# Rescheduling of weight-split and residual work on the vector and scalar engines around the attention loop and before the feed-forward stage

A Trainium2 kernel in raw Bass, reviewed for correctness before it was run.

## The reference

~~~python
import jax, jax.numpy as jnp
from jax import lax
import numpy as np
D_MODEL = 1024
BATCH = 1
SEQ = 256
DEPTH = 4
CHUNK = 64
N_MIXERS = 3
HEAD_DIM = 64
N_HEADS = D_MODEL // HEAD_DIM
FOX_BLOCK = 128
B_LEFT_CHUNKS = 8
REL_CLIP = 128
C_KV_HEADS = N_HEADS // 8
C_GROUP = N_HEADS // C_KV_HEADS
C_WINDOW = 128
C_LEFT_CHUNKS = C_WINDOW // CHUNK - 1
ROPE_THETA = 10000.0
D_FF = 2816
CONV_WIDTH = 3
PLE_DIM = 256
EPS = 1e-6
FORGET_BIAS = 4.0
N_A = (DEPTH + 2) // 3
N_B = (DEPTH + 1) // 3
N_C = DEPTH // 3
kernel_name = "hybrid_streaming_fox_relpos_swa_convffn"
def rms_norm(x, g):
    xf = x.astype(jnp.float32)
    y = xf * lax.rsqrt(jnp.mean(xf * xf, axis=-1, keepdims=True) + EPS)
    return (y * g.astype(jnp.float32)).astype(x.dtype)
def rope(x):
    S = x.shape[1]
    half = HEAD_DIM // 2
    inv = ROPE_THETA ** (-jnp.arange(half, dtype=jnp.float32) / half)
    ang = jnp.arange(S, dtype=jnp.float32)[:, None] * inv[None, :]
    cos = jnp.cos(ang)[None, :, None, :]
    sin = jnp.sin(ang)[None, :, None, :]
    xf = x.astype(jnp.float32)
    x1, x2 = xf[..., :half], xf[..., half:]
    return jnp.concatenate([x1 * cos - x2 * sin, x2 * cos + x1 * sin], axis=-1).astype(x.dtype)
def chunk_band(x, n_prev):
    B, S, H, Dh = x.shape
    nc = S // CHUNK
    xp = jnp.pad(x, ((0, 0), (n_prev * CHUNK, 0), (0, 0), (0, 0)))
    xc = xp.reshape(B, nc + n_prev, CHUNK, H, Dh)
    band = jnp.stack([xc[:, w:w + nc] for w in range(n_prev + 1)], axis=2)
    return band.reshape(B, nc, (n_prev + 1) * CHUNK, H, Dh)
def band_valid(nc, n_prev):
    c_idx = jnp.arange(nc)[:, None]
    w = jnp.arange((n_prev + 1) * CHUNK)[None, :] // CHUNK
    return c_idx - n_prev + w >= 0
def fox_mixer(h, w_in, b_f, qn, kn):
    B, S, D = h.shape
    proj = h @ w_in
    q = rms_norm(proj[..., :D].reshape(B, S, N_HEADS, HEAD_DIM), qn)
    k = rms_norm(proj[..., D:2 * D].reshape(B, S, N_HEADS, HEAD_DIM), kn)
    v = proj[..., 2 * D:3 * D].reshape(B, S, N_HEADS, HEAD_DIM)
    log_f = jax.nn.log_sigmoid((proj[..., 3 * D:] + b_f).astype(jnp.float32))
    cum = jnp.cumsum(log_f, axis=1).transpose(0, 2, 1)
    scale = HEAD_DIM ** -0.5
    outs = []
    for start in range(0, S, FOX_BLOCK):
        end = start + FOX_BLOCK
        s = jnp.einsum('bqhd,bkhd->bhqk', q[:, start:end], k[:, :end]).astype(jnp.float32) * scale
        s = s + cum[:, :, start:end, None] - cum[:, :, None, :end]
        mask = (start + jnp.arange(FOX_BLOCK))[:, None] >= jnp.arange(end)[None, :]
        s = jnp.where(mask, s, -jnp.inf)
        pr = jax.nn.softmax(s, axis=-1).astype(v.dtype)
        outs.append(jnp.einsum('bhqk,bkhd->bqhd', pr, v[:, :end]))
    return jnp.concatenate(outs, axis=1).reshape(B, S, D)
def chunk_relpos_mixer(h, w_in, rel_bias, qn, kn):
    B, S, D = h.shape
    nc = S // CHUNK
    L = (B_LEFT_CHUNKS + 1) * CHUNK
    proj = h @ w_in
    q = rms_norm(proj[..., :D].reshape(B, S, N_HEADS, HEAD_DIM), qn)
    k = rms_norm(proj[..., D:2 * D].reshape(B, S, N_HEADS, HEAD_DIM), kn)
    v = proj[..., 2 * D:].reshape(B, S, N_HEADS, HEAD_DIM)
    qc = q.reshape(B, nc, CHUNK, N_HEADS, HEAD_DIM)
    kb = chunk_band(k, B_LEFT_CHUNKS)
    vb = chunk_band(v, B_LEFT_CHUNKS)
    s = jnp.einsum('bcqhd,bckhd->bchqk', qc, kb).astype(jnp.float32) * (HEAD_DIM ** -0.5)
    rel = B_LEFT_CHUNKS * CHUNK + jnp.arange(CHUNK)[:, None] - jnp.arange(L)[None, :]
    idx = jnp.clip(rel, -REL_CLIP, REL_CLIP) + REL_CLIP
    bias = rel_bias[idx].astype(jnp.float32).transpose(2, 0, 1)
    s = s + bias[None, None]
    valid = band_valid(nc, B_LEFT_CHUNKS)
    s = jnp.where(valid[None, :, None, None, :], s, -jnp.inf)
    pr = jax.nn.softmax(s, axis=-1).astype(vb.dtype)
    return jnp.einsum('bchqk,bckhd->bcqhd', pr, vb).reshape(B, S, D)
def swa_sink_mixer(h, w_in, sinks, qn, kn):
    B, S, D = h.shape
    nc = S // CHUNK
    kvd = C_KV_HEADS * HEAD_DIM
    proj = h @ w_in
    q = rope(rms_norm(proj[..., :D].reshape(B, S, N_HEADS, HEAD_DIM), qn))
    k = rope(rms_norm(proj[..., D:D + kvd].reshape(B, S, C_KV_HEADS, HEAD_DIM), kn))
    v = proj[..., D + kvd:].reshape(B, S, C_KV_HEADS, HEAD_DIM)
    qc = q.reshape(B, nc, CHUNK, C_KV_HEADS, C_GROUP, HEAD_DIM)
    kb = chunk_band(k, C_LEFT_CHUNKS)
    vb = chunk_band(v, C_LEFT_CHUNKS)
    s = jnp.einsum('bcqngd,bcknd->bcngqk', qc, kb).astype(jnp.float32) * (HEAD_DIM ** -0.5)
    valid = band_valid(nc, C_LEFT_CHUNKS)
    s = jnp.where(valid[None, :, None, None, None, :], s, -jnp.inf)
    sink = jnp.broadcast_to(
        sinks.astype(jnp.float32).reshape(C_KV_HEADS, C_GROUP)[None, None, :, :, None, None],
        s.shape[:-1] + (1,))
    pr = jax.nn.softmax(jnp.concatenate([s, sink], axis=-1), axis=-1)[..., :-1].astype(vb.dtype)
    return jnp.einsum('bcngqk,bcknd->bcqngd', pr, vb).reshape(B, S, D)
def conv_ffn(h, w_up, conv_w, conv_b, w_down):
    u = h @ w_up
    u = lax.conv_general_dilated(
        u, conv_w[:, None, :], window_strides=(1,), padding=[(CONV_WIDTH - 1, 0)],
        dimension_numbers=('NWC', 'WIO', 'NWC'), feature_group_count=2 * D_FF) + conv_b
    gate, up = u[..., :D_FF], u[..., D_FF:]
    return (jax.nn.silu(gate) * up) @ w_down
def setup_inputs(seed: int = 0) -> dict:
    key = jax.random.key(seed)
    ks = jax.random.split(key, 24)
    f32 = jnp.float32
    D = D_MODEL
    nrm = lambda k, shape, s: jax.random.normal(k, shape, f32) * s
    gain = lambda k, shape: 1.0 + 0.05 * jax.random.normal(k, shape, f32)
    c_cols = D + 2 * C_KV_HEADS * HEAD_DIM
    return {
        "x": nrm(ks[0], (BATCH, SEQ, D), 1.0),
        "p": nrm(ks[1], (DEPTH, BATCH, SEQ, PLE_DIM), 1.0),
        "attn_norm": gain(ks[2], (DEPTH, D)),
        "w_in_a": nrm(ks[3], (N_A, D, 3 * D + N_HEADS), D ** -0.5),
        "b_f": FORGET_BIAS + 0.5 * jax.random.normal(ks[4], (N_A, N_HEADS), f32),
        "qn_a": gain(ks[5], (N_A, HEAD_DIM)),
        "kn_a": gain(ks[6], (N_A, HEAD_DIM)),
        "w_in_b": nrm(ks[7], (N_B, D, 3 * D), D ** -0.5),
        "rel_bias": nrm(ks[8], (N_B, 2 * REL_CLIP + 1, N_HEADS), 0.5),
        "qn_b": gain(ks[9], (N_B, HEAD_DIM)),
        "kn_b": gain(ks[10], (N_B, HEAD_DIM)),
        "w_in_c": nrm(ks[11], (N_C, D, c_cols), D ** -0.5),
        "sinks": nrm(ks[12], (N_C, N_HEADS), 0.5),
        "qn_c": gain(ks[13], (N_C, HEAD_DIM)),
        "kn_c": gain(ks[14], (N_C, HEAD_DIM)),
        "w_o": nrm(ks[15], (DEPTH, D, D), D ** -0.5),
        "ffn_norm": gain(ks[16], (DEPTH, D)),
        "w_up": nrm(ks[17], (DEPTH, D, 2 * D_FF), D ** -0.5),
        "conv_w": nrm(ks[18], (DEPTH, CONV_WIDTH, 2 * D_FF), CONV_WIDTH ** -0.5),
        "conv_b": nrm(ks[19], (DEPTH, 2 * D_FF), 0.01),
        "w_down": nrm(ks[20], (DEPTH, D_FF, D), D_FF ** -0.5),
        "ple_norm": gain(ks[21], (DEPTH, D)),
        "w_ple_gate": nrm(ks[22], (DEPTH, D, D), D ** -0.5),
        "w_ple_proj": nrm(ks[23], (DEPTH, PLE_DIM, D), PLE_DIM ** -0.5),
    }
def reference(x, p, attn_norm, w_in_a, b_f, qn_a, kn_a, w_in_b, rel_bias, qn_b, kn_b,
              w_in_c, sinks, qn_c, kn_c, w_o, ffn_norm, w_up, conv_w, conv_b, w_down,
              ple_norm, w_ple_gate, w_ple_proj):
    for i in range(DEPTH):
        m, j = i % N_MIXERS, i // N_MIXERS
        h = rms_norm(x, attn_norm[i])
        if m == 0:
            o = fox_mixer(h, w_in_a[j], b_f[j], qn_a[j], kn_a[j])
        elif m == 1:
            o = chunk_relpos_mixer(h, w_in_b[j], rel_bias[j], qn_b[j], kn_b[j])
        else:
            o = swa_sink_mixer(h, w_in_c[j], sinks[j], qn_c[j], kn_c[j])
        x = x + o @ w_o[i]
        x = x + conv_ffn(rms_norm(x, ffn_norm[i]), w_up[i], conv_w[i], conv_b[i], w_down[i])
        gate = jax.nn.sigmoid(rms_norm(x, ple_norm[i]) @ w_ple_gate[i])
        x = x + gate * (p[i] @ w_ple_proj[i])
    return x
_drawn_inputs = setup_inputs
def setup_inputs(seed=0):
    import zlib
    import numpy as np
    out = dict(_drawn_inputs(seed))
    spreads = {}
    factors = {'qn_a': 3.612,
     'kn_a': 4.14,
     'qn_b': 8.0,
     'kn_b': 8.0,
     'sinks': 8.0,
     'qn_c': 8.0,
     'kn_c': 8.0,
     'conv_b': 4.768,
     'ple_norm': 3.917}
    for name, (base, spread) in spreads.items():
        noise = np.random.default_rng([zlib.crc32(name.encode()), seed]).standard_normal(out[name].shape)
        drawn = base * np.exp(spread * noise) if base else spread * noise
        out[name] = __import__('jax').numpy.asarray(drawn.astype(out[name].dtype))
    for name, factor in factors.items():
        out[name] = (out[name] * factor).astype(out[name].dtype)
    return out
~~~

## The kernel before

This version passed the check below.

Parts that the change does not touch are left out, as marked.

~~~python
from contextlib import ExitStack
import concourse.bass as bass
from concourse import mybir
import numpy as np
F32 = mybir.dt.float32
F32R = mybir.dt.float32r
ALU = mybir.AluOpType
ACT = mybir.ActivationFunctionType
AX = mybir.AxisListType
P = 128
D = 1024
SEQ = 256
DEPTH = 4
TT = SEQ // P
KC = D // P
HEADS = 16
HD = 64
D_FF = 2816
FC = D_FF // P
PLE = 256
EPS = 1e-6
CHUNK = 64
BIG = 1.0e30
FOX, REL, SWA = 0, 1, 2
MIXER = [i % 3 for i in range(DEPTH)]
UNIT = 2048
HALF = UNIT // 2
RING = 4
RAW = 4
IN_UNITS = {FOX: 12, REL: 12, SWA: 5}
ROW_UNITS = 4
DOWN_UNITS = FC // 2
DOWN_TAIL = 3
FIRST_IN, FIRST_O, FIRST_PLE, FIRST_UP, FIRST_DOWN, FIRST_GATE = [], [], [], [], [], []
_u = 0
for _m in MIXER:
    FIRST_IN.append(_u)
    FIRST_O.append(_u + IN_UNITS[_m])
    FIRST_PLE.append(FIRST_O[-1] + ROW_UNITS)
    FIRST_UP.append(FIRST_PLE[-1] + 1)
    FIRST_DOWN.append(FIRST_UP[-1] + FC)
    FIRST_GATE.append(FIRST_DOWN[-1] + DOWN_UNITS)
    _u = FIRST_GATE[-1] + ROW_UNITS
UNITS = _u
BLOCKS = {
    FOX: [("q", 0, 2), ("k", 0, 2), ("q", 1, 2), ("k", 1, 2), ("v", 0, 2), ("v", 1, 2)],
    REL: [("q", 0, 2), ("k", 0, 2), ("q", 1, 2), ("k", 1, 2), ("v", 0, 2), ("v", 1, 2)],
    SWA: [("kv", 0, 1), ("q", 0, 2), ("q", 1, 2)],
}
SEQUENCE = {m: [(0, 0), (1, 0), (0, 1), (1, 1)] + [(i, t) for i in range(2, len(b)) for t in range(TT)]
            for m, b in BLOCKS.items()}
FIRST_BLOCK = [sum(len(BLOCKS[m]) for m in MIXER[:i]) for i in range(DEPTH)]
ITEMS = {m: [s for s in SEQUENCE[m] if b[s[0]][0] != "v"] for m, b in BLOCKS.items()}
VS = {m: [s for s in SEQUENCE[m] if "v" in b[s[0]][0]] for m, b in BLOCKS.items()}
FIRST_ITEM = [sum(len(ITEMS[m]) for m in MIXER[:i]) for i in range(DEPTH)]
FIRST_V = [sum(len(VS[m]) for m in MIXER[:i]) for i in range(DEPTH)]
C_MASKF, C_MASKW, C_MASKB, C_SEL, C_COS, C_SIN, C_END = np.cumsum([0, SEQ, SEQ, 64, HEADS, 64, 128]).tolist()
S_GAIN, S_SINK, S_END = np.cumsum([0, DEPTH * 2 * HD, HEADS]).tolist()
CUM_LO = 32
PAIRS = HEADS // 2
LAG = {FOX: 1, REL: 1, SWA: 2}
EARLY_PIECES = {FOX: 8, REL: 8, SWA: 3}
STEP_PIECES = {FOX: {0: (8, 9), 1: (10, 11), 2: (12,), 3: (13,), 4: (14,), 5: (15,)}, SWA: {0: (3,)}}
STEP_PIECES[REL] = STEP_PIECES[FOX]
ITEMS_AFTER_PIECE = {FOX: {1: (2,), 3: (3,), 6: (4,), 7: (5,)}, SWA: {0: (2,), 1: (3,)}}
ITEMS_AFTER_PIECE[REL] = ITEMS_AFTER_PIECE[FOX]
STEP_ITEMS = {FOX: {1: (6, 7)}, REL: {1: (6, 7)}, SWA: {2: (4,), 3: (5,)}}
RSTD_ORDER = {FOX: range(8), REL: range(8), SWA: (0, 2, 1, 3, 4, 5)}
STEP_O = {FOX: {6: ((0, 0),), 7: ((1, 0),), 8: ((0, 1), (1, 1))},
          SWA: {6: ((0, 0),), 8: ((1, 0), (0, 1)), 9: ((1, 1),), 10: ((2, 0),)}}
STEP_O[REL] = STEP_O[FOX]
O_TAIL = {FOX: ((2, 0), (2, 1), (3, 0), (3, 1)), SWA: ((2, 1), (3, 0), (3, 1))}
O_TAIL[REL] = O_TAIL[FOX]
BEFORE_STEP_V = {FOX: {2: (1,)}, REL: {2: (1,)}, SWA: {}}
STEP_V = {FOX: {1: (0,), 4: (2,), 5: (3,)}, SWA: {}}
STEP_V[REL] = STEP_V[FOX]
STEP_SPLITS = {FOX: {1: (16,), 2: (17, 18), 3: (19,), 4: (20,), 5: (21,), 6: (22,), 7: (23,)},
               SWA: {3: (4,), 4: (5,), 5: (6,), 6: (7,), 7: (8,), 8: (9,)}}
STEP_SPLITS[REL] = STEP_SPLITS[FOX]
LAST_UNIT = [u for L in range(DEPTH) for u in (FIRST_PLE[L] - 1, FIRST_GATE[L] - 1, FIRST_GATE[L] + ROW_UNITS - 1)]
def last_block(m):
    return len(BLOCKS[m]) - 1
def item_heads(m, block):
    return 2 if BLOCKS[m][block][0] == "kv" else 8
def pieces(m):
    return [(i, g, t) for i in range(2, len(BLOCKS[m])) for g in range(BLOCKS[m][i][2]) for t in range(TT)]
class Chain:
    def __init__(self, engine, sem):
        self.engine, self.sem, self.n = engine, sem, 0
    def inc(self, ins):
        ins.then_inc(self.sem, 1)
        self.n += 1
    def wait(self):
        self.engine.wait_ge(self.sem, self.n)
def over_units(engine, first, count, body, peel=False):
    turns = count // RING
    def call(j, i):
        u = first + j
        half = lambda q: ((2 * u + q) % RAW, (2 * u + q) // RAW + 1 + (0 if i is None else i * (2 * RING // RAW)))
        body(u if i is None else i * RING + u, u % RING, half, j if i is None else i * RING + j)
    for j in range(RING if peel else 0):
        call(j, None)
    with engine.Fori(int(peel), turns) as i:
        for j in range(RING):
            call(j, i)
    for j in range(turns * RING, count):
        call(j, None)
def half_of(u):
    return lambda q: ((2 * u + q) % RAW, (2 * u + q) // RAW + 1)
def trunk(nc, weights, x_in, p_in, gains, gain0_in, smalls, gainT_in, bf_in, conv, wf_in, rel_in, ident_in, consts_in, out):
    with ExitStack() as ctx:
        sb = lambda name, shape, dt=F32, c=ctx: c.enter_context(nc.sbuf_tensor(name, shape, dt))
        sem = lambda name: ctx.enter_context(nc.semaphore(name))
        w_raw = sb("w_raw", [P, RAW, HALF])
        w_hi = sb("w_hi", [P, RING, UNIT], F32R)
        w_lo = sb("w_lo", [P, RING, UNIT], F32R)
        x = sb("x", [P, TT, D])
        tok = sb("tok", [P, TT, D])
        hT = sb("hT", [P, KC, 2, SEQ], F32R)
        hT_hi, hT_lo = hT[:, :, 0, :], hT[:, :, 1, :]
        gain = sb("gain", [P, D])
        ident = sb("ident", [P, P])
        consts = sb("consts", [P, C_END])
        small = sb("small", [P, S_END])
        nsink = sb("nsink", [P, HEADS])
        gainT = sb("gainT", [P, DEPTH, 2])
        gain0 = sb("gain0", [P, KC])
        conv_sb = sb("conv_sb", [P, DEPTH, FC, 8])
        wf_raw = sb("wf_raw", [P, 2, KC, HEADS])
        wf_hi = sb("wf_hi", [P, 2, KC, HEADS], F32R)
        wf_lo = sb("wf_lo", [P, 2, KC, HEADS], F32R)
        p_hi = sb("p_hi", [P, 2, SEQ], F32R)
        p_lo = sb("p_lo", [P, 2, SEQ], F32R)
        ssq = sb("ssq", [P, TT, 2])
        rstd = sb("rstd", [P, TT])
        hsum = sb("hsum", [P, 4, 8])
        hrstd = sb("hrstd", [P, 2, 8])
        neghalf = sb("neghalf", [P, 8])
        nmax = sb("nmax", [P, 2, HEADS])
        den = sb("den", [P, 2, HEADS])
        esink = sb("esink", [P, 2, HEADS])
        bf = sb("bf", [HEADS, 2])
        sel = sb("sel", [P, HEADS], F32R)
        cum = sb("cum", [P, SEQ], F32R)
        with ExitStack() as ffn:
            gT_hi = sb("gT_hi", [P, FC, SEQ], F32R, ffn)
            gT_lo = sb("gT_lo", [P, FC, SEQ], F32R, ffn)
            gate_c = sb("gate_c", [P, 2, SEQ], F32, ffn)
            up_c = sb("up_c", [P, 2, SEQ], F32, ffn)
            cross_c = sb("cross_c", [P, 2, SEQ], F32, ffn)
            both_c = sb("both_c", [P, 2, SEQ], F32, ffn)
            pp = sb("pp", [P, TT, D], F32, ffn)
        with ExitStack() as early:
            sb("unused", [P, 20 * SEQ], F32, early)
            p_late = sb("p_late", [P, 2, SEQ], F32, early)
        qT_hi = sb("qT_hi", [P, HEADS // 2, SEQ], F32R)
        qT_lo = sb("qT_lo", [P, HEADS // 2, SEQ], F32R)
        kT_hi = sb("kT_hi", [P, HEADS // 2, SEQ], F32R)
        kT_lo = sb("kT_lo", [P, HEADS // 2, SEQ], F32R)
        v_hi = sb("v_hi", [P, TT, D], F32R)
        v_lo = sb("v_lo", [P, TT, D], F32R)
        pT_hi = sb("pT_hi", [P, 2, 2, 3 * P], F32R)
        pT_lo = sb("pT_lo", [P, 2, 2, 3 * P], F32R)
        qn = sb("qn", [P, 3, 512])
        with ExitStack() as only_fox:
            fz = sb("fz", [HEADS, SEQ], F32, only_fox)
            fe = sb("fe", [HEADS, SEQ], F32, only_fox)
            fmin = sb("fmin", [HEADS, SEQ], F32, only_fox)
        with ExitStack() as only_swa:
            rope_c = sb("rope_c", [P, 512], F32, only_swa)
            rope_s = sb("rope_s", [P, 2, 512], F32, only_swa)
            qr = sb("qr", [P, TT, HEADS], F32, only_swa)
            rtab = sb("rtab", [P, 2, 2, TT, HD], F32, only_swa)
        with ExitStack() as only_rel:
            rel = sb("rel", [P, 2, 2, SEQ], F32, only_rel)
            p_end = sb("p_end", [P, 2, SEQ], F32, only_rel)
        def p_raw(L):
            return p_late[:] if MIXER[L] == SWA else p_end[:]
        tok_row = tok[:].rearrange("p t d -> p (t d)")
        SC = {FOX: 4, REL: 4, SWA: 6}
        sq = tok_row[:, 0:512]
        sc_tok = tok_row[:, 512:512 + 4 * 3 * P].rearrange("p (b n) -> p b n", b=4)
        sc_gain = gain[:, 0:2 * 3 * P].rearrange("p (b n) -> p b n", b=2)
        def sc(m, h):
            slot = h % SC[m]
            return sc_tok[:, slot, :] if slot < 4 else sc_gain[:, slot - 4, :]
        psum = ctx.enter_context(nc.psum_tensor("bank", [P, 8, 512], F32))
        bank = [psum[:, i, :] for i in range(8)]
# ... lines 189 to 349 left out
        def _(act):
# ... lines 351 to 432 left out
            for L in range(DEPTH):
# ... lines 434 to 558 left out
                for s in range(PAIRS + LAG[m] + 2):
# ... lines 560 to 589 left out
                    if s == PAIRS + 1:
                        split_next(FIRST_O[L])
                n1 = 3 * L + 1
                split_next(FIRST_O[L] + 1)
                split_next(FIRST_O[L] + 2)
                square(n1, 0)
                square(n1, 1)
                act.wait_ge(ple_first, L + 1)
                for b in range(2):
                    nc.scalar.activation(pp[:, 0, b * 512:(b + 1) * 512], ple_banks[b][:, :], ACT.Copy).then_inc(pp_first, 1)
                round_hT(n1, 0)
                split_half(FIRST_O[L] + 3, 0)
                round_hT(n1, 1)
                split_half(FIRST_O[L] + 3, 1)
                split_next(FIRST_PLE[L])
# ... lines 605 to 645 left out
        def _(dve):
# ... lines 647 to 676 left out
            def normalise(n, t):
# ... lines 678 to 680 left out
                for b in range(2):
# ... lines 682 to 685 left out
                    nc.vector.scalar_tensor_tensor(tok[:, t, c], x[:, t, c], rstd[:, t:t + 1], gain[:, c],
                                                   ALU.mult, ALU.mult).then_inc(tok_ready, 1)
            def rest_hT(n, t, parts=(0, 1)):
                for b in parts:
                    dve.wait_ge(hT_hi_ready, 4 * n + 2 * t + b + 1)
# ... lines 691 to 700 left out
            def norm(n, units, add, between=None):
                units = list(units)
                add(0)
                if n % 3 == 0:
# ... lines 705 to 707 left out
                    split_half(units[1], 0)
                    rest_hT(n, 0)
                    split_half(units[1], 1)
                    add(1)
                    split_next(units[-2])
                else:
                    normalise(n, 0)
                    for u in units[:-2]:
                        split_next(u)
                    rest_hT(n, 0)
                    split_next(units[-2])
                    add(1)
                if between:
                    split_next(units[-1])
                    normalise(n, 1)
                    between()
                    rest_hT(n, 1)
                else:
                    normalise(n, 1)
                    split_next(units[-1])
                    rest_hT(n, 1)
            dve.wait_ge(x_landed[0], 16)
            normalise(0, 0)
            dve.wait_ge(gain0_landed, 16)
            for b in range(2):
                split_lo(0, 0, half_of(0), halves=(b,))
                rest_hT(0, 0, parts=(b,))
            split_lo(1, 1, half_of(1))
            dve.wait_ge(x_landed[1], 16)
            normalise(0, 1)
            split_lo(2, 2, half_of(2))
            rest_hT(0, 1)
            split_lo(3, 3, half_of(3))
            dve.wait_ge(wf_hi_ready, 1)
            nc.vector.tensor_tensor(wf_lo[:], wf_raw[:], wf_hi[:].bitcast(F32), ALU.subtract).then_inc(wf_ready, 1)
            for L in range(DEPTH):
# ... lines 744 to 755 left out
                def turn_item(i):
                    n, cols = item0 + i, item_cols(m, i)
                    blk, t = ITEMS[m][i]
                    heads = cols // HD
                    which = 0 if BLOCKS[m][blk][0] == "q" else 1
                    dve.wait_ge(raw_ready, n + 1)
                    if which:
                        item = qn[:, n % 3, 0:cols].rearrange("p (h d) -> p h d", d=HD)
                        dve.wait_ge(hrstd_ready, rstd_count(L, i))
                        nc.vector.tensor_tensor(item, item, hrstd[:, n % 2, 0:heads].unsqueeze(2).to_broadcast([P, heads, HD]),
                                                ALU.mult).then_inc(qn_scaled, 1)
                        dve.wait_ge(qn_scaled, i // 2 + 1)
                    if i >= 2:
                        dve.wait_ge(qn_ready, n - 1)
                    halves = lambda a: a.rearrange("p (h a d) -> p h a d", a=2, d=HD // 2)
                    src, dst, table = halves(qn[:, n % 3, 0:cols]), halves(rope_s[:, i % 2, 0:cols]), rtab[:, which, 1, t, :]
                    for a in range(2):
                        ins = nc.vector.tensor_tensor(dst[:, :, a, :], src[:, :, 1 - a, :],
                                                      table[:, (1 - a) * HD // 2:(2 - a) * HD // 2].unsqueeze(1)
                                                      .to_broadcast([P, heads, HD // 2]), ALU.mult)
                    ins.then_inc(rope_s_ready, 1)
                def rest_items(*items):
                    for i in items:
                        n = item0 + i
                        dve.wait_ge(qkT_hi_ready, n + 1)
                        hi, lo, c, k = item_place(m, i)
                        t = ITEMS[m][i][1]
                        part = (slice(None), slice(c, c + k), slice(t * P, (t + 1) * P))
                        src = item_bank(m, i)[:, 0:k * P].rearrange("p (c s) -> p c s", c=k)
                        if m == SWA:
                            ins = nc.vector.tensor_tensor(lo[part], src, hi[part].bitcast(F32), ALU.subtract)
                        else:
                            ins = nc.vector.scalar_tensor_tensor(lo[part], src, item_gain(L, i), hi[part].bitcast(F32),
                                                                 ALU.mult, ALU.subtract)
                        ins.then_inc(qkT_ready, 1)
                def rest_v(j):
                    blk, t = VS[m][j]
                    kind, c, _ = BLOCKS[m][blk]
                    src = in_bank(blk, t)
                    dve.wait_ge(v_hi_ready, v0 + j + 1)
                    if kind == "v":
                        cols = slice(c * 512, (c + 1) * 512)
                        ins = nc.vector.tensor_tensor(v_lo[:, t, cols], src[:, :], v_hi[:, t, cols].bitcast(F32), ALU.subtract)
                    else:
                        for twice in range(2):
                            at = lambda a: a[:, t, 0:256].rearrange("p (h c d) -> p h c d", c=2, d=HD)[:, :, twice, :]
                            ins = nc.vector.tensor_tensor(at(v_lo), src[:, P:2 * P].rearrange("p (h d) -> p h d", d=HD),
                                                          at(v_hi).bitcast(F32), ALU.subtract)
                    ins.then_inc(v_ready, 1)
                def gate_in():
                    k = L // 3
                    dve.wait_ge(f_done, k + 1)
                    nc.vector.tensor_scalar(fz[:], aux[1][0:HEADS, 0:SEQ], bf[:, k:k + 1], None, ALU.add).then_inc(f_z, 1)
                def gate_sum():
                    k = L // 3
                    own.inc(nc.vector.tensor_scalar(fmin[:], fz[:], 0.0, None, ALU.min))
                    own.wait()
                    dve.wait_ge(f_ln, k + 1)
                    nc.vector.tensor_tensor_scan(fz[:], fmin[:], fe[:], 0.0, ALU.add, ALU.subtract).then_inc(cum_sum, 1)
                def rest_cum():
                    dve.wait_ge(cum_hi_ready, L // 3 + 1)
                    for r in (HD + CUM_LO, CUM_LO):
                        ins = nc.vector.tensor_tensor(cum[r:r + HEADS, :], fz[:], cum[0:HEADS, :].bitcast(F32), ALU.subtract)
                    ins.then_inc(cum_ready, 1)
                first = FIRST_IN[L]
                if m == SWA:
                    sum_item(0)
                    rest_v(0)
                    sum_item(1)
                    turn_item(0)
                    turn_item(1)
                    split_half(first, 0)
                    sum_item(2)
                    rest_v(1)
                    split_half(first, 1)
                    turn_item(2)
                    sum_item(3)
                    turn_item(3)
                    rest_items(0, 1)
                    split_next(first + 1)
                    rest_items(2, 3)
                else:
                    sum_item(0)
                    sum_item(1)
                    split_next(first)
                    sum_item(2)
                    split_next(first + 1)
                    split_next(first + 2)
                    sum_item(3)
                    split_next(first + 3)
                    rest_items(0)
                    if m == FOX:
                        gate_in()
                    rest_items(1)
                    if m == FOX:
                        gate_sum()
                        rest_items(2)
                        sum_item(4)
                        rest_cum()
                        sum_item(5)
                        split_next(first + 4)
                    else:
                        split_next(first + 4)
                        rest_items(2)
                        sum_item(4)
                        sum_item(5)
                    split_next(first + 5)
                    rest_items(3)
                    split_next(first + 6)
                    sum_item(6)
                    rest_items(4)
                    sum_item(7)
                    split_next(first + 7)
                    rest_items(5)
                def mask_scores(h):
                    g = HEADS * L + h
                    dve.wait_ge(s_done, g + 1)
                    if h >= SC[m]:
                        dve.wait_ge(pt_done, g - SC[m] + 1)
                    if m == REL:
                        dve.wait_ge(bias_ready, h // 2 + 1)
                    for qb in range(2):
                        c0, c1 = (0, P) if qb == 0 else (P, 3 * P)
                        table = rel[:, (h // 2) % 2, h % 2, :] if m == REL else maskF if m == FOX else maskW
                        nc.vector.tensor_tensor_reduce(out=sc(m, h)[:, c0:c1], in0=aux[h % 2][:, qb * SEQ:qb * SEQ + c1 - c0],
                                                       in1=table[:, P * (1 - qb):SEQ], scale=-1.0 if m == REL else 1.0,
                                                       scalar=-3.0e38 if m == SWA else 3.0e38, op0=ALU.add,
                                                       op1=ALU.max if m == SWA else ALU.min,
                                                       accum_out=nmax[:, qb, h:h + 1]).then_inc(s_min, 1)
                def sink_sums(pair):
                    hs = slice(2 * pair, 2 * pair + 2)
                    dve.wait_ge(s_min, 2 * (HEADS * L + 2 * pair + 2))
                    dve.wait_ge(hrstd_ready, item0 + (4 if pair < 4 else 6))
                    own.inc(nc.vector.tensor_tensor(nmax[:, :, hs], nmax[:, :, hs], qr[:, :, hs], ALU.mult))
                    own.wait()
                    nc.vector.scalar_tensor_tensor(nmax[:, :, hs], nmax[:, :, hs], -1.0,
                                                   nsink[:, hs].unsqueeze(1).to_broadcast([P, 2, 2]),
                                                   ALU.mult, ALU.min).then_inc(max_ready, 1)
                    dve.wait_ge(max_ready, pair + 1)
                    nc.vector.tensor_tensor(esink[:, :, hs], nmax[:, :, hs], sink[:, hs].unsqueeze(1).to_broadcast([P, 2, 2]),
                                            ALU.add).then_inc(esum_ready, 1)
                def invert_sums(h):
                    dve.wait_ge(p_ready, 2 * (HEADS * L + h + 1))
                    nc.vector.reciprocal(den[:, :, h:h + 1], den[:, :, h:h + 1]).then_inc(rden_ready, 1)
                def invert_with_sinks(pair):
                    hs = slice(2 * pair, 2 * pair + 2)
                    dve.wait_ge(p_ready, 2 * (HEADS * L + 2 * pair + 2))
                    dve.wait_ge(esink_ready, pair + 1)
                    own.inc(nc.vector.tensor_tensor(den[:, :, hs], den[:, :, hs], esink[:, :, hs], ALU.add))
                    own.wait()
                    nc.vector.reciprocal(den[:, :, hs], den[:, :, hs]).then_inc(rden_ready, 2)
                def rest_pT(h):
                    pair = h // 2
                    dve.wait_ge(pt_hi_ready, HEADS * L + h + 1)
                    nc.vector.tensor_tensor(pT_lo[:, pair % 2, h % 2, :], pt_bank(h)[:, 0:3 * P],
                                            pT_hi[:, pair % 2, h % 2, :].bitcast(F32), ALU.subtract).then_inc(pt_ready, 1)
                def rest_o(pair):
                    dve.wait_ge(o_hi_ready, PAIRS * L + pair + 1)
                    for e in range(2):
                        r = slice(e * HD, (e + 1) * HD)
                        ins = nc.vector.tensor_tensor(hT_lo[r, pair, :], value_bank(pair)[r, e * SEQ:(e + 1) * SEQ],
                                                      hT_hi[r, pair, :].bitcast(F32), ALU.subtract)
                    ins.then_inc(o_ready, 1)
                if m == SWA:
                    dve.wait_ge(sink_ready, 1)
                for s in range(PAIRS + LAG[m] + 2):
                    for j in BEFORE_STEP_V[m].get(s, ()):
                        rest_v(j)
                    if s < PAIRS:
                        mask_scores(2 * s)
                        mask_scores(2 * s + 1)
                        if m == SWA:
                            sink_sums(s)
                    if m == SWA:
                        if LAG[m] <= s < PAIRS + LAG[m]:
                            rest_pT(2 * (s - LAG[m]))
                            rest_pT(2 * (s - LAG[m]) + 1)
                        rest_items(*STEP_ITEMS[m].get(s, ()))
                        if 1 <= s < 4:
                            invert_with_sinks(s - 1)
                        if s >= LAG[m] + 2:
                            rest_o(s - LAG[m] - 2)
                    else:
                        for j in STEP_SPLITS[m].get(s - 1, ()):
                            split_half(first, j)
                    if m != SWA and s < PAIRS:
                        invert_sums(2 * s)
                        invert_sums(2 * s + 1)
                    if m == SWA:
                        for j in STEP_SPLITS[m].get(s - 1, ()):
                            split_half(first, j)
                        if 3 <= s < PAIRS:
                            invert_with_sinks(s)
                    else:
                        if s >= LAG[m] + 2:
                            rest_o(s - LAG[m] - 2)
                        for j in STEP_V[m].get(s, ()):
                            rest_v(j)
                        if LAG[m] <= s < PAIRS + LAG[m]:
                            rest_pT(2 * (s - LAG[m]))
                            rest_pT(2 * (s - LAG[m]) + 1)
                    if m != SWA:
                        rest_items(*STEP_ITEMS[m].get(s, ()))
                    if m == SWA and s < 2:
                        sum_item(4 + s)
                        turn_item(4 + s)
                    if s == PAIRS + 1:
                        dve.wait_ge(ps_hi, L + 1)
                        nc.vector.tensor_tensor(p_lo[:], p_raw(L), p_hi[:].bitcast(F32), ALU.subtract).then_inc(ps_ready, 1)
                        split_next(FIRST_O[L])
                n1 = 3 * L + 1
                split_next(FIRST_O[L] + 1)
                split_half(FIRST_O[L] + 2, 0)
                add_tile(n1, 0)
                split_half(FIRST_O[L] + 2, 1)
                add_tile(n1, 1)
                normalise(n1, 0)
                normalise(n1, 1)
                rest_hT(n1, 0)
                split_half(FIRST_O[L] + 3, 0)
                rest_hT(n1, 1)
                split_half(FIRST_O[L] + 3, 1)
                dve.wait_ge(unit_used, FIRST_PLE[L] + 1)
                for b in range(2):
                    nc.vector.tensor_copy(pp[:, 1, b * 512:(b + 1) * 512], ple_banks[2 + b][:, :]).then_inc(pp_second, 1)
                split_next(FIRST_PLE[L])
                def up_unit(u, slot, half, k):
                    b = slot % 2
                    c = conv_sb[:, L, k, :]
                    dve.wait_ge(cross_out, k + (FC * L + 1))
                    if not isinstance(k, int) or FC * L + k >= 1:
                        dve.wait_ge(conv_done, k + FC * L)
                    nc.vector.tensor_tensor(both_c[:], up_banks(L, slot)[:, :, 0:SEQ], cross_c[:], ALU.add).then_inc(up_sum, 1)
                    if not isinstance(k, int) or k:
                        split_lo(u + (RING - 1), (slot - 1) % RING, lambda q: ((half(q)[0] - 2) % RAW, None), halves=(1,))
                    dve.wait_ge(conv_first, k * 2 + (2 * FC * L + 2))
                    for tap in (1, 0):
                        lag = 2 - tap
                        for side, buf in ((0, gate_c), (1, up_c)):
                            if tap == 0:
                                dve.wait_ge(conv_tap, k * 2 + (2 * FC * L + side + 1))
                            ins = nc.vector.scalar_tensor_tensor(
                                buf[:, b, lag:SEQ], both_c[:, side, 0:SEQ - lag],
                                c[:, 4 * side + tap:4 * side + tap + 1], buf[:, b, lag:SEQ], ALU.mult, ALU.add)
                            if tap == 1:
                                ins.then_inc(conv_tap, 1)
                    ins.then_inc(conv_done, 1)
                    split_lo(u + RING, slot, half, halves=(0,))
                if L == 0:
                    dve.wait_ge(conv_landed, 16)
                over_units(dve, FIRST_UP[L], FC, up_unit, peel=True)
                split_half(FIRST_UP[L], 2 * FC - 1)
                over_units(dve, FIRST_DOWN[L], DOWN_UNITS - DOWN_TAIL, split_looped)
                norm(3 * L + 2, group(L, "down"), lambda t: add_tile(3 * L + 2, t))
                if L + 1 < DEPTH:
                    norm(3 * L + 3, group(L, "gate"), lambda t: add_gated(L, t))
                else:
                    add_gated(L, 0)
                    add_gated(L, 1)
        @block.gpsimd
        def _(pool):
            own = Chain(pool, pool_own)
            def load_gain(n):
                pool.wait_ge(tok_ready, 4 * n)
                pool.dma_start(gain[:], bass.AP(gains.tensor, n * D, [[0, P], [1, D]])).then_inc(gain_landed, 16)
            def load_bias(pair):
                pool.dma_start(rel[:, pair % 2, :, :], rel_in[:, 2 * pair:2 * pair + 2, :]).then_inc(rel_landed[pair % 2], 16)
            def rsqrt(dst, src, width, done):
                own.inc(nc.gpsimd.tensor_scalar(src, src, EPS, None, ALU.add))
                own.wait()
                nc.gpsimd.tensor_tensor(dst, src, neghalf[:, 0:width], ALU.pow).then_inc(done, 1)
            def norm_rstd(n):
                for t in range(TT):
                    pool.wait_ge(ssq_ready, 2 * n + t + 1)
                    own.inc(nc.gpsimd.tensor_tensor(ssq[:, t, 0:1], ssq[:, t, 0:1], ssq[:, t, 1:2], ALU.add))
                    own.wait()
                    rsqrt(rstd[:, t:t + 1], ssq[:, t, 0:1], 1, rstd_ready)
            own.inc(nc.gpsimd.memset(neghalf[:], -0.5))
            own.wait()
            norm_rstd(0)
            pool.dma_start(p_raw(0), p_in[0]).then_inc(p_landed, 16)
            pool.dma_start(wf_raw[:], wf_in).then_inc(wf_landed, 16)
            pool.dma_start(gainT[:], gainT_in).then_inc(small_landed, 16)
            pool.dma_start(bf[:], bf_in).then_inc(small_landed, 16)
            nc.gpsimd.memset(cum[:].bitcast(F32), 0.0).then_inc(cum_zero, 1)
            pool.dma_start(small[:], bass.AP(smalls.tensor, 0, [[0, P], [1, S_END]])).then_inc(small_landed, 16)
            pool.wait_ge(small_landed, 48)
            for L in range(DEPTH):
                if MIXER[L] != SWA:
                    nc.gpsimd.tensor_scalar(gainT[:, L, 0:1], gainT[:, L, 0:1], HD ** -0.5 if MIXER[L] == REL else -(HD ** -0.5),
                                            None, ALU.mult).then_inc(gainT_ready, 1)
            own.inc(nc.gpsimd.tensor_scalar(hgain[:, :, 0, :], hgain[:, :, 0, :], HD ** -0.5, None, ALU.mult))
            own.wait()
            for L in range(DEPTH):
                m = MIXER[L]
                item0 = FIRST_ITEM[L]
                if L:
                    pool.wait_ge(unit_used, FIRST_GATE[L - 1])
                    pool.dma_start(p_raw(L), p_in[L]).then_inc(p_landed, 16)
                    norm_rstd(3 * L)
                    pool.wait_ge(x_ready, 12 * L)
                if m != SWA:
                    load_gain(3 * L + 1)
                if m == REL:
                    load_bias(0)
                    load_bias(1)
                if m == SWA:
                    for which in range(2):
                        for table, a in ((cos.unsqueeze(2).to_broadcast([P, TT, 2, HD // 2]), 0), (sin, 1)):
                            own.inc(nc.gpsimd.tensor_tensor(
                                rtab[:, which, a, :, :].rearrange("p t (a d) -> p t a d", a=2),
                                table,
                                hgain[:, L, which, :].rearrange("p (a d) -> p a d", a=2).unsqueeze(1).to_broadcast([P, TT, 2, HD // 2]),
                                ALU.mult))
                    own.wait()
                def item_rstd(i):
                    n, heads = item0 + i, item_heads(m, ITEMS[m][i][0])
                    blk, t = ITEMS[m][i]
                    kind, c, _ = BLOCKS[m][blk]
                    pool.wait_ge(hsum_ready, n + 1)
                    into = qr[:, t, 8 * c:8 * c + 8] if m == SWA and kind == "q" else hrstd[:, n % 2, 0:heads]
                    rsqrt(into, hsum[:, n % 4, 0:heads], heads, hrstd_ready)
                def scale_item(i):
                    n, heads = item0 + i, item_heads(m, ITEMS[m][i][0])
                    item = qn[:, n % 3, 0:heads * HD].rearrange("p (h d) -> p h d", d=HD)
                    pool.wait_ge(raw_ready, n + 1)
                    pool.wait_ge(hrstd_ready, n + 1)
                    nc.gpsimd.tensor_tensor(item, item, hrstd[:, n % 2, 0:heads].unsqueeze(2).to_broadcast([P, heads, HD]),
                                            ALU.mult).then_inc(qn_ready, 1)
                def turn_item(i):
                    n, heads = item0 + i, item_heads(m, ITEMS[m][i][0])
# ... lines 1087 to 1467 left out
def kernel(**inputs):
# ... lines 1469 to 1482 left out
    arrays = {
# ... lines 1484 to 1489 left out
        "gainT_in": np.tile(np.stack(heads).transpose(2, 0, 1), (2, 1, 1)),
# ... lines 1491 to 1499 left out
    args = {k: nc.dram_tensor(k, val.shape, F32, kind="ExternalInput").ap() for k, val in arrays.items()}
    out = nc.dram_tensor("out", (SEQ, D), F32, kind="ExternalOutput").ap()
# ... lines 1502 to 1505 left out
~~~

## The change

The change moves weight-splitting work off busy points of the attention schedule. In the sliding-window layer, the last split halves are spread over later steps. In the FOX and REL layers, one unit split and the rest of item 5 now follow the first two masked scores, so the softmax chain starts earlier. Before the FFN, the second tile of `hT_lo` is finished ahead of the next weight split, so its consumer can start sooner.

~~~diff
--- before.py
+++ after.py
@@ -74,9 +74,9 @@
 BEFORE_STEP_V = {FOX: {2: (1,)}, REL: {2: (1,)}, SWA: {}}
 STEP_V = {FOX: {1: (0,), 4: (2,), 5: (3,)}, SWA: {}}
 STEP_V[REL] = STEP_V[FOX]
 STEP_SPLITS = {FOX: {1: (16,), 2: (17, 18), 3: (19,), 4: (20,), 5: (21,), 6: (22,), 7: (23,)},
-               SWA: {3: (4,), 4: (5,), 5: (6,), 6: (7,), 7: (8,), 8: (9,)}}
+               SWA: {3: (4,), 4: (5,), 6: (6,), 7: (7,), 9: (8,), 10: (9,)}}
 STEP_SPLITS[REL] = STEP_SPLITS[FOX]
 LAST_UNIT = [u for L in range(DEPTH) for u in (FIRST_PLE[L] - 1, FIRST_GATE[L] - 1, FIRST_GATE[L] + ROW_UNITS - 1)]
 def last_block(m):
     return len(BLOCKS[m]) - 1
@@ -864,10 +864,8 @@
                     split_next(first + 6)
                     sum_item(6)
                     rest_items(4)
                     sum_item(7)
-                    split_next(first + 7)
-                    rest_items(5)
                 def mask_scores(h):
                     g = HEADS * L + h
                     dve.wait_ge(s_done, g + 1)
                     if h >= SC[m]:
@@ -923,8 +921,11 @@
                         rest_v(j)
                     if s < PAIRS:
                         mask_scores(2 * s)
                         mask_scores(2 * s + 1)
+                        if m != SWA and s == 0:
+                            split_next(first + 7)
+                            rest_items(5)
                         if m == SWA:
                             sink_sums(s)
                     if m == SWA:
                         if LAG[m] <= s < PAIRS + LAG[m]:
@@ -971,10 +972,10 @@
                 add_tile(n1, 1)
                 normalise(n1, 0)
                 normalise(n1, 1)
                 rest_hT(n1, 0)
+                rest_hT(n1, 1)
                 split_half(FIRST_O[L] + 3, 0)
-                rest_hT(n1, 1)
                 split_half(FIRST_O[L] + 3, 1)
                 dve.wait_ge(unit_used, FIRST_PLE[L] + 1)
                 for b in range(2):
                     nc.vector.tensor_copy(pp[:, 1, b * 512:(b + 1) * 512], ple_banks[2 + b][:, :]).then_inc(pp_second, 1)
~~~

## The check

The check is the build for the chip, then a run in the instruction-level simulator with its race detector on. The run must end, and the outputs must be finite and agree with the reference within bounds. The ways it can end:

A. it passes
B. a data race: two accesses to the same memory (SBUF, PSUM or DRAM) that nothing orders, a PSUM bank conflict among them
C. a semaphore race: a wait that different increments can meet, or an increment or clear that is not ordered with a wait and can change what the wait sees
D. deadlock or hang: instructions wait on each other for ever, whether the build finds the cycle, the simulator stops, or the run times out
E. NaN or inf turns up in an output or on the way
F. wrong values: finite, but they differ from the reference by more than the check allows
G. a read of memory that was never written or still holds another tile's data, or an access out of bounds
H. the build refuses the kernel: no space, an operand or instruction that the hardware rules do not allow, or a check of the builder such as low-precision accumulation
I. the chip stops the program with an error

## The review, before the run

**How the split ring is numbered.** `split_lo(u + RING, slot, half, halves=(0,))` and the closing `split_half(FIRST_UP[L], 2 * FC - 1)` fix the convention. `split_half(first, j)` refills the slot of unit `first + j//2` with half `j%2` of the unit `RING` later. `w_raw` has `RAW = 4` half slots, so half j shares its raw slot with half j+4.

**SWA table (least trusted).** `IN_UNITS[SWA]` is 5. Halves 8 and 9 therefore prepare unit `first+8`, which is `FIRST_O+3`. `split_next(FIRST_O[L])` is halves 10 and 11, unit `FIRST_PLE`, and stays at `if s == PAIRS + 1`, step 9.

DVE runs the table at `STEP_SPLITS[m].get(s - 1, ())`:

- Before: half 8 at step 8, half 9 at step 9, then 10 and 11 at the end of step 9. This is strictly ascending.
- After: half 6 at step 7, 7 at step 8, **10 and 11 at step 9**, 8 at step 10, 9 at step 11.

The loop runs 12 steps (0 to 11), so no half is lost. The order is now 6, 7, 10, 11, 8, 9.

Whether this matters depends on how completion is signalled, and the helper bodies are not shown. The visible calls point to one running count. `over_units` hands each body a symbolic `u`. One DVE call passes `None` as the per-slot count, so DVE waits on something computed from `u`, such as 2u+q+1. `unit_used` is likewise a single count.

Suppose half j is published as count base+j+1:

- After half 7 the lo count is base+8, and half 10 makes it base+9.
- A loader waiting for base+9 believes half 8 is split. It then issues half 12 into half 8's raw slot.
- DVE reads that slot only at step 10, so a DMA write and a DVE read of `w_raw` have no order. Half 13 against half 9 has the same fault.
- PE would wait for base+10 for unit `FIRST_O+3`, and half 11 meets that count. The tail pieces `(3, 0), (3, 1)` also need `o_ready`. `rest_o(7)` in step 11 precedes `split_half(first, 9)`, so it does not cover `w_lo` of half 9.

The ACT side probably runs 8, 10, 11, 9. DVE's wait for half 11 (base+12) then needs ACT's step 10. The pT, o and p work DVE owes by step 9 precedes that wait, so this looks like delay, not a cycle. It also places ACT's landing waits before the early loads, so a semaphore race is less likely. Only completion counts kept per slot would make the new order harmless.

**Moved `split_next(first + 7)` and `rest_items(5)`.** Heads 0 and 1 use block 0 of q and k, which are items 0 to 3, all finished before the loop. Item 5 is the second half of q. Unit `first+11` feeds pieces 14 and 15, at steps 4 and 5, so its split is early enough. ACT's half 18 at step 2 needs the raw slot of half 14, which DVE now frees at step 0.

The remaining risk is PSUM. If `item_bank(m, 5)` were `aux[1]`, or if PE put piece 9 before the scores in a shared bank, then `mask_scores(1)` would wait on a score that waits on `rest_items(5)` behind it. That is a deadlock in layer 0. Items 6 and 7 are transposed during step 1, while scores occupy `aux`, which suggests other banks. It is not proven.

**`rest_hT(n1, 1)` moved up.** ACT's order is `round_hT(n1, 0)`, half 0, `round_hT(n1, 1)`, half 1. Both normalises are already issued. ACT's half 0 and half 1 need raw slots freed by the split of `FIRST_O+1`, which is earlier. The halves stay in order, so this is safe.

**Other checks.**
- FOX and REL `STEP_SPLITS` are unchanged and end at DVE step 8, before `split_next(FIRST_O[L])`.
- Total increments per layer are unchanged, so later layers' wait values still hold.
- Shapes, dtypes, arithmetic and allocation are untouched. No new uninitialised read and no build rule is involved.

Chances: A 18%, B 56%, C 4%, D 15%, E 1%, F 4%, G 1%, H 0.5%, I 0.5%.

Forecast: B.

## The result

The version failed with a data race.

~~~text
RaceCondition: Single-core race (core 0)
READ(w_raw) without proper synchronization with prior op WRITE(w_raw) that updates raw_landed0 to 960, but this READ only waited on raw_landed0 >= 944. The prior op is SDMA packets on HWDGE queue of SP (qSPDynamicHW) engines 0,1,2,3,4,5,6,7,8,9,10,11,12,13,14,15 (#240 on engine 0).
Prior Instruction I-74 :  SP DMACopy out=[dt.float32@w_raw_set:[[4096, 128], [1, 1024]], R64[SP_bcreg0_lo:SP_bcreg0_hi]] in=[dt.float32@weights_set:R[SP_tmp_72][[1024, 128], [1, 1024]], R64[SP_bcreg0_lo:SP_bcreg0_hi]] queue=qSPDynamicHW mode=Copy oob_is_err=True cce_op=AluOpType.bypass single_packet=False ant_dge_precooked=True  update:S[raw_landed0]+=16
Current Instruction I-5150 : DVE TensorTensor wait:S[hi_ready]>=233 out=[dt.float32r@w_lo_set:[[8192, 128], [1, 1024]]] in=[dt.float32@w_raw_set:[[4096, 128], [1, 1024]], dt.float32@w_hi_set:[[8192, 128], [1, 1024]]] op=AluOpType.subtract  update:S[lo_ready]++1
~~~

## The repair

A later version passed the same check. Against the failing version:

~~~diff
--- before.py
+++ after.py
@@ -69,19 +69,19 @@
 STEP_O = {FOX: {6: ((0, 0),), 7: ((1, 0),), 8: ((0, 1), (1, 1))},
           SWA: {6: ((0, 0),), 8: ((1, 0), (0, 1)), 9: ((1, 1),), 10: ((2, 0),)}}
 STEP_O[REL] = STEP_O[FOX]
 O_TAIL = {FOX: ((2, 0), (2, 1), (3, 0), (3, 1)), SWA: ((2, 1), (3, 0), (3, 1))}
 O_TAIL[REL] = O_TAIL[FOX]
 BEFORE_STEP_V = {FOX: {2: (1,)}, REL: {2: (1,)}, SWA: {}}
 STEP_V = {FOX: {1: (0,), 4: (2,), 5: (3,)}, SWA: {}}
 STEP_V[REL] = STEP_V[FOX]
 STEP_SPLITS = {FOX: {1: (16,), 2: (17, 18), 3: (19,), 4: (20,), 5: (21,), 6: (22,), 7: (23,)},
-               SWA: {3: (4,), 4: (5,), 6: (6,), 7: (7,), 9: (8,), 10: (9,)}}
+               SWA: {3: (4,), 4: (5,), 6: (6,), 7: (7,), 8: (8, 9)}}
 STEP_SPLITS[REL] = STEP_SPLITS[FOX]
 LAST_UNIT = [u for L in range(DEPTH) for u in (FIRST_PLE[L] - 1, FIRST_GATE[L] - 1, FIRST_GATE[L] + ROW_UNITS - 1)]
 def last_block(m):
     return len(BLOCKS[m]) - 1
 def item_heads(m, block):
     return 2 if BLOCKS[m][block][0] == "kv" else 8
 def pieces(m):
     return [(i, g, t) for i in range(2, len(BLOCKS[m])) for g in range(BLOCKS[m][i][2]) for t in range(TT)]
 class Chain:
~~~

## Why

**The fault.** The SWA row of `STEP_SPLITS` moved two weight halves behind a call that prepares later ones. The changed line is `SWA: {3: (4,), 4: (5,), 6: (6,), 7: (7,), 9: (8,), 10: (9,)}}`. DVE reads the table with `STEP_SPLITS[m].get(s - 1, ())`, so it now does halves 8 and 9 in steps 10 and 11. At the end of step 9 it runs `split_next(FIRST_O[L])` under `if s == PAIRS + 1`, which is halves 10 and 11. The DVE order went from 6, 7, 8, 9, 10, 11 to 6, 7, 10, 11, 8, 9.

**The numbers.** Summing the unit table gives `FIRST_IN` 108, `FIRST_O` 113, `FIRST_PLE` 117 and `FIRST_UP` 118 for the SWA layer. Half j of the table belongs to unit 108 + 4 + j//2. Numbered from the start of the kernel it is half 224 + j.

- Half 8 is half 232: unit 116, first half. By `((2 * u + q) % RAW, (2 * u + q) // RAW + 1)` it uses raw slot 0 and is landing 59 there, and 59 × 16 = 944.
- The next half in raw slot 0 is half 236: unit 118, first half, landing 60, and 60 × 16 = 960.

These are the two values in the message. The reader waits `S[hi_ready]>=233`, which is 232 + 1, so the hi count is a running count over halves. The reader's `w_lo_set` operand has no offset, which fits unit 116 (116 % 4 = 0), first half. So the raced instruction is DVE's split of table half 8, and the write is the load of half 236 into the same slot.

**The order of events.** The reader ends with `update:S[lo_ready]++1`. After half 231 that count is 232. In step 9 DVE completes halves 234 and 235, which takes it to 233 and 234. A loader that needs half 232 consumed before it refills slot 0 would wait for 233. Half 234 supplies that value while DVE has not yet read half 232. The SP DMA then writes the slot, and DVE reads it in step 10. DVE's known ordering covers landing 59 only, so nothing orders the read with landing 60.

**The repair.** It changes one line, to `8: (8, 9)`. DVE now does both halves in step 9, above the `s == PAIRS + 1` branch, so the order is 6 to 11 ascending again. Count 233 once more means half 232. This cures the fault: the read is again finished before the count that releases its slot. Keys 6 and 7 keep their moved places and were harmless. The moved `split_next(first + 7)` with `rest_items(5)`, and the moved `rest_hT(n1, 1)`, are untouched by the repair. The later version passed with them, so they are not the cause.

**Not settled.** The SP loader's wait is not printed, so a running wait on `lo_ready` is inferred from the counts and from the repair. The run stopped at the first report. Half 9 against half 237, and PE taking unit 116 at count 234 before its `w_lo` was complete, follow from the same arithmetic but were not run.

## On a chip

Yes, it could do harm: the refill could land before or during DVE's read, so `w_lo` for part of unit 116 would be another unit's raw weights minus the old `w_hi`, giving silently wrong values if the load wins. This rests on the code and on the Trainium skill's "Trainium Architecture — The Big Picture", which calls unsynchronised access to the same memory a real hazard; whether the load wins on a given run depends on timing that was not measured.

## The review in hindsight

The review named the cause and chose the right letter. The deciding step was to map the table through `get(s - 1, ())`, place `split_next(FIRST_O[L])` in the same sequence, and write out "The order is now 6, 7, 10, 11, 8, 9." It then inferred a running count from the symbolic `u` that `over_units` hands to its body, from the `None` that one `split_lo` call in `up_unit` gives as the per-slot count, and from the single count `unit_used`. From that it predicted that half 10 would supply the value a loader takes to mean half 8, with half 12 written under DVE's step 10 read.

With base = 224, its base+9 is 233, and halves 8 and 12 are the halves 232 and 236 worked out from the message. It marked the loader's wait as a supposition, since the helpers were not printed. Its deadlock worry over `rest_items(5)` did not come true: the repaired version keeps that move and passes. No real flaw.

## What to carry to other kernels

When a running count stands for "items up to n are done", the order in which items are processed is part of the synchronisation. After editing a schedule table, write out the full sequence, including fixed calls outside the table and any offset such as `s - 1`, and check that it still ascends. An item moved past its successor can let the successor's increment release the earlier item's buffer, even though the totals still match.
